# A change to a kernel

A Trainium2 kernel in raw Bass. Each change is traced through the code before it is run; then its result is given, and at the end why.

## The inputs

From the reference program:

~~~python
D_MODEL = 1024
BATCH = 1
SEQ = 256
DEPTH = 2
N_A_LAYERS = DEPTH // 2
N_B_LAYERS = DEPTH - N_A_LAYERS
EPS = 1e-6
NEG_INF = -1e30
GDN_QK_HEADS = 8
GDN_V_HEADS = 16
GDN_HEAD_DIM = 128
GDN_QK_DIM = GDN_QK_HEADS * GDN_HEAD_DIM
GDN_V_DIM = GDN_V_HEADS * GDN_HEAD_DIM
GDN_CONV_DIM = 2 * GDN_QK_DIM + GDN_V_DIM
GDN_IN_DIM = GDN_CONV_DIM + GDN_V_DIM + 2 * GDN_V_HEADS
GDN_CONV_WIDTH = 4
GDN_CHUNK = 64
SWA_Q_HEADS = 16
SWA_KV_HEADS = 4
SWA_GROUP = SWA_Q_HEADS // SWA_KV_HEADS
SWA_HEAD_DIM = 64
SWA_WINDOW = 128
SWA_BLOCK = 128
REL_BUCKETS = 32
REL_MAX_DISTANCE = 128
D_FF = 2816
FFN_CONV_WIDTH = 3
DEPTH_2 = 1
CHUNK = 64
Q_BLOCK = 128
GLA_HEADS = 4
GLA_DK = 128
GLA_DV = 256
GLA_LOWRANK = 16
GLA_GATE_TEMP = 16.0
MLA_HEADS = 8
MLA_Q_LORA = 384
MLA_KV_LORA = 256
MLA_NOPE = 128
MLA_ROPE = 64
MLA_V = 128
ROPE_THETA = 10000.0
D_FF_2 = ((8 * D_MODEL // 3 + 255) // 256) * 256
NORM_EPS = 1e-6
D_IN = sum(IN_SPLITS)
GLA_WIDTH = GLA_HEADS * GLA_DV
def setup_inputs(seed=0):
    out = dict(first_inputs(seed))
    for name, value in second_inputs(seed + 1).items():
        if name != "x":
            out[name + "_2"] = value
    return out
def setup_inputs(seed=0):
    import zlib
    import numpy as np
    out = dict(_drawn_inputs(seed))
    spreads = {}
    factors = {'kv_norm_w': 6.245,
     'b_norm_w': 8.0,
     'b_sinks': 15.092,
     'gla_norm_2': 27.816,
     'q_norm_2': 8.0,
     'kv_norm_2': 8.0,
     'b_gate_2': 8.0,
     'post_mix_norm_2': 3.307,
     'pre_ffn_norm_2': 3.408,
     'post_ffn_norm_2': 49.477,
     'b_a2_2': 3.87}
    for name, (base, spread) in spreads.items():
        noise = np.random.default_rng([zlib.crc32(name.encode()), seed]).standard_normal(out[name].shape)
        drawn = base * np.exp(spread * noise) if base else spread * noise
        out[name] = jnp.asarray(drawn.astype(out[name].dtype))
    for name, factor in factors.items():
        out[name] = (out[name] * factor).astype(out[name].dtype)
    return out
~~~

## The kernel

This version passes the check below. Parts that the changes do not touch are left out, as marked.

~~~python
from contextlib import ExitStack
import numpy as np
import concourse.bass as bass
from concourse import mybir
F32 = mybir.dt.float32
F32R = mybir.dt.float32r
I32 = mybir.dt.int32
ALU = mybir.AluOpType
ACT = mybir.ActivationFunctionType
AX = mybir.AxisListType
P = 128
SEQ, NT = 256, 2
D, KD = 1024, 8
UNIT = 1024
RING = 6
EPS = 1e-6
BIG = 1e30
VH = 16
QKH = 8
HD = 128
FF, NF = 2816, 22
AH, AHD = 16, 64
GH, GDV = 4, 256
MH = 8
QL, KVL = 384, 256
BANDX = 383
PLAN = [("ba", 1), ("qk", 16), ("z", 16), ("v", 16), ("wout", 16), ("ffn0", 3 * NF), ("kv", 4), ("wq", 8), ("wo", 8),
# ... lines 28 to 30 left out
BASE, _n = {}, 0
for _name, _count in PLAN:
    BASE[_name] = _n
    _n += _count
UNITS = _n
COLS = [("a_norm", 8), ("ffn0_norm", 8), ("kv_norm", 8), ("b_norm", 8), ("ffn1_norm", 8),
        ("pre_mix", 8), ("pre_ffn", 8), ("out_norm", 1), ("gla_norm", 2), ("q_norm", 3),
        ("kv2_norm", 2), ("conv_a", 32 * 4), ("conv0", 44 * 3), ("bias0", 44), ("conv1", 44 * 3),
        ("bias1", 44), ("final_col", 8), ("inv_freq", 1), ("rope_sign", 1), ("chunk_of", 2)]
COL, _n = {}, 0
for _name, _count in COLS:
    COL[_name] = _n
    _n += _count
NCOLS = _n
TABS = [("ident", 128), ("buckets", 384), ("ones", 128), ("tri", 128), ("future", 128),
        ("later", 128), ("chunk_mask", 384)]
TAB, _n = {}, 0
for _name, _count in TABS:
    TAB[_name] = _n
    _n += _count
NTABS = _n
# ... lines 52 to 58 stand in the diff
def build(nc, x, stream, cols, tabs, rows, w_a2, rel_table, positions, out, band_scratch):
    with ExitStack() as ctx:
        def sb(name, shape, dt=F32):
            return ctx.enter_context(nc.sbuf_tensor(name, shape, dt))
        def sem(name):
            return ctx.enter_context(nc.semaphore(name))
        def sems(stage, names):
            return Named(**{n: sem(f"{stage}_{n}") for n in names.split()})
        raw = sb("raw", [P, RING, UNIT])
        whi = sb("whi", [P, RING, UNIT], F32R)
        wlo = sb("wlo", [P, RING, UNIT], F32R)
        xhi = sb("xhi", [P, 16, SEQ], F32R)
        xlo = sb("xlo", [P, 16, SEQ], F32R)
        fhi = sb("fhi", [P, 4, SEQ], F32R)
# ... lines 73 to 78 left out
        cosT = sb("cosT", [P, SEQ])
        sinT = sb("sinT", [P, SEQ])
        small = sb("small", [P, 48])
        stat = sb("stat", [P, 72])
        AREA = 19900
        area = sb("area", [P, AREA])
        def carve(offset, *shape):
            n = int(np.prod(shape))
            assert offset + n <= AREA, (offset, n)
            v = area[:, offset:offset + n]
            if len(shape) == 2:
                v = v.rearrange("p (a b) -> p a b", a=shape[0])
            if len(shape) == 3:
                v = v.rearrange("p (a b c) -> p a b c", a=shape[0], b=shape[1])
            return v, offset + n
        ps = [ctx.enter_context(nc.psum_tensor(f"bank{b}", [P, 512], F32)) for b in range(6)]
# ... lines 95 to 99 left out
        def colv(name, i=0):
            c = COL[name] + i
            return col[:, c:c + 1] if isinstance(c, int) else col[:, bass.ds(c, 1)]
        ident, ones, tri = tabv("ident"), tabv("ones"), tabv("tri")
        landed = [sem(f"landed{s}") for s in range(RING)]
        hi_ready, lo_ready, unit_done = sem("hi_ready"), sem("lo_ready"), sem("unit_done")
        def load_unit(sp, n):
            if not n.first:
                sp.wait_ge(lo_ready, n.u - RING + 1)
            src = stream[n.u] if isinstance(n.u, int) else stream[bass.ds(n.u, 1)].rearrange("a p c -> p (a c)")
            sp.dma_start(raw[:, n.s, :], src).then_inc(landed[n.s], 16)
        def round_unit(act, n):
            act.wait_ge(landed[n.s], 16 * n.q + 16)
            if not n.first:
                act.wait_ge(unit_done, n.u - RING + 1)
            act.activation(whi[:, n.s, :], raw[:, n.s, :], ACT.Copy).then_inc(hi_ready, 1)
        def rest_of_unit(pool, n):
            pool.wait_ge(hi_ready, n.u + 1)
            pool.tensor_tensor(wlo[:, n.s, :], raw[:, n.s, :], whi[:, n.s, :].bitcast(F32),
                               ALU.subtract).then_inc(lo_ready, 1)
        def refill(act, n):
            k = n if isinstance(n, Named) else unit(n)
            if isinstance(k.u, int) and k.u + RING >= UNITS:
                return
            round_unit(act, Named(u=k.u + RING, q=k.q + 1, s=k.s, first=False))
# ... lines 125 to 128 left out
        def weights_still(pe, n, outs, kts, xs, split=None):
            pe.wait_ge(lo_ready, n.u + 1)
            i = 0
            for o in outs:
                for k in range(kts):
# ... lines 134 to 136 left out
                    mm = three(o, whi[:, n.s, w], wlo[:, n.s, w], xhi[:, xs + k, :], xlo[:, xs + k, :],
# ... lines 138 to 140 left out
        def tokens_still(pe, n, banks, slots, width, ah, al, first, last, halves_first=False, bank_done=None):
            pe.wait_ge(lo_ready, n.u + 1)
# ... lines 143 to 146 left out
            for t, h in order:
                tok = slice(t * P, t * P + P)
                for i, k in enumerate(slots):
                    w0 = (i * halves + h) * width
                    w = slice(w0, w0 + width)
                    mm = three(banks[t][h], ah[:, k, tok], al[:, k, tok], whi[:, n.s, w],
                               wlo[:, n.s, w], first and i == 0, last and i == len(slots) - 1)
# ... lines 154 to 156 left out
        def half_still(pe, n, h, slot, first, last=False):
            pe.wait_ge(lo_ready, n.u + 1)
            w = slice(h * 512, h * 512 + 512)
            for t in range(NT):
                tok = slice(t * P, t * P + P)
                mm = three(ACC[t][h], xhi[:, slot, tok], xlo[:, slot, tok], whi[:, n.s, w], wlo[:, n.s, w], first, last)
# ... lines 163 to 173 left out
        dve_link = chain(nc.vector, "dve_chain")
        act_link = chain(nc.scalar, "act_chain")
        root_tmp = sb("root_tmp", [P, 32])
        def inverse_root(dve, y, w, n, eps, tmp):
            dve_link(dve.tensor_scalar(w, w, 1.0 / n, eps, ALU.mult, ALU.add))
            dve_link(dve.tensor_scalar(y.bitcast(I32), w.bitcast(I32), -0.5, float(0x5F3759DF), ALU.mult, ALU.add))
# ... lines 180 to 183 left out
        def inverse_root_of_one(dve, y, w, n, eps, tmp, done=None):
            dve_link(dve.tensor_scalar(w, w, -0.5 / n, -0.5 * eps, ALU.mult, ALU.add))
            dve_link(dve.tensor_scalar(y.bitcast(I32), w.bitcast(I32), -0.5,
                                       float(0x5F3759DF - 0x400000 - 0x40000000), ALU.mult, ALU.add))
# ... lines 188 to 203 left out
        def weight_of(name, k):
            return 1.0 if name is None else colv(name, k % 2 if name == "gla_norm" else k)
# ... lines 206 to 219 left out
        def lo_of(dve, key, copy, k):
            name, slot = TURNS[key][copy]
            dve.wait_ge(TR.hi, split_of(key, copy)(k | 1))
            dve.scalar_tensor_tensor(xlo[:, slot + k, :], turn_bank(key, k // 2)[:, k % 2 * SEQ:k % 2 * SEQ + SEQ],
                                     weight_of(name, k), xhi[:, slot + k, :].bitcast(F32), ALU.mult,
                                     ALU.subtract).then_inc(TR.lo, 1)
# ... lines 226 to 237 left out
        def root_dve(dve, key, pad, done=None, first=None):
# ... lines 239 to 245 left out
            if first is not None:
                for t in range(NT):
                    c = root_of(first)[:, t:t + 1]
# ... lines 249 to 251 left out
            dve_link(dve.tensor_scalar(y.bitcast(I32), w.bitcast(I32), -0.5,
                                       float(0x5F3759DF - 0x400000 - 0x40000000), ALU.mult, ALU.add))
# ... lines 254 to 274 left out
        def raw_dve(dve, key, last_unit):
# ... lines 276 to 281 left out
            for k in range(KD):
# ... lines 283 to 291 left out
        def two_still(pe, key, units, outs):
            for half in range(2):
                turn_half(pe, key, half)
                for k in range(4 * half, 4 * half + 4):
                    pe.wait_ge(TR.lo, split_of(key)(k))
                    for n, o in zip(units, outs):
                        pe.wait_ge(lo_ready, n.u + 1)
                        w = slice(k * P, k * P + P)
                        mm = three(o, whi[:, n.s, w], wlo[:, n.s, w], xhi[:, k, :], xlo[:, k, :], k == 0, k == KD - 1)
                        if k == KD - 1:
# ... lines 302 to 308 left out
        FS = sems("ffn", "scaled first tap conv silu act hi lo")
        ffn_g, _o = carve(AREA - 6 * SEQ, 2, SEQ)
        ffn_v, _o = carve(_o, 2, SEQ)
        ffn_a, _o = carve(_o, 2, SEQ)
# ... lines 313 to 320 left out
        def ffn_pe(pe, f, conv):
            s, key, before = FS, FKEY[f], NF * f
            bank_free, per_tile = (s.conv, 2) if conv else (s.act, 1)
            def up(j, i):
                for half, what in enumerate(("gate", "val")):
                    if j >= 2:
                        pe.wait_ge(bank_free, per_tile * (before + j - 2) + 4 * per_tile * i + (half + 1 if conv else 1))
                    weights_still(pe, ffn_unit(f, j, i, what), [ps[4 + j % 2 * 2 + half][:, 0:SEQ]], KD, 0)
            def down(j, i, first=False, last=False):
                pe.wait_ge(s.lo, before + j + 4 * i + 1)
                p = j % 4
                tokens_still(pe, ffn_unit(f, j, i, "down"), ACC, [0], 512, fhi[:, p:p + 1, :],
                             flo[:, p:p + 1, :], first, last, last, RS.bank if last else None)
# ... lines 334 to 339 left out
            down(0, 0, first=True)
# ... lines 341 to 350 left out
            else:
                last_two = [ffn_unit(f, j, 0, "down") for j in (NF - 2, NF - 1)]
                for t in range(NT):
                    for h in range(2):
                        for j, n in zip((NF - 2, NF - 1), last_two):
                            pe.wait_ge(s.lo, before + j + 1)
                            pe.wait_ge(lo_ready, n.u + 1)
                            tok, w, p = slice(t * P, t * P + P), slice(h * 512, h * 512 + 512), j % 4
                            mm = three(ACC[t][h], fhi[:, p, tok], flo[:, p, tok], whi[:, n.s, w], wlo[:, n.s, w],
# ... lines 360 to 364 left out
        def ffn_act(act, f, conv):
            s, before = FS, NF * f
            def tile_of(j, i):
                tile, p = j + 4 * i, j % 2
                for half, (what, dst) in enumerate((("gate", ffn_g), ("val", ffn_v))):
# ... lines 370 to 375 left out
                    if conv:
                        act.activation(dst[:, p, :], src, ACT.Identity, bias=colv(f"bias{f}", tile + half * NF),
                                       scale=colv(f"conv{f}", 88 + tile + half * NF)).then_inc(s.first, 1)
                    elif half == 0:
                        act.activation(dst[:, p, :], src, ACT.Silu).then_inc(s.silu, 1)
# ... lines 381 to 401 left out
        def ffn_dve(dve, f, conv):
# ... lines 403 to 407 left out
            def tile_of(j, i):
                tile, p = j + 4 * i, j % 2
                if conv:
                    for half, (what, dst) in enumerate((("gate", ffn_g), ("val", ffn_v))):
                        src, y = ps[4 + p * 2 + half], dst[:, p, :]
                        nth = 2 * (before + tile) + half + 1
                        scaled(j, i, half, what)
                        dve.wait_ge(s.first, nth)
                        dve.scalar_tensor_tensor(y[:, 1:SEQ], src[:, 0:SEQ - 1],
                                                 colv(f"conv{f}", 44 + tile + half * NF), y[:, 1:SEQ],
                                                 ALU.mult, ALU.add).then_inc(s.tap, 1)
                        dve.wait_ge(s.tap, nth)
                        dve.scalar_tensor_tensor(y[:, 2:SEQ], src[:, 0:SEQ - 2],
                                                 colv(f"conv{f}", tile + half * NF), y[:, 2:SEQ],
# ... lines 422 to 434 left out
                dve.tensor_tensor(flo[:, j % 4, :], ffn_a[:, p, :], fhi[:, j % 4, :].bitcast(F32),
                                  ALU.subtract).then_inc(s.lo, 1)
# ... lines 437 to 442 left out
        CV = sems("conv", "root bcast root_copied scaled first tap conv silu square turned copied_k")
        GT = sems("gate", "copied ba rates exp absx logs g beta cum cum_copied masks")
        QK, _o = carve(0, 16, SEQ)
        ZS, _o = carve(_o, NT, VH * HD)
        MU, _o = carve(_o, 32, P)
        DA, _o = carve(_o, 32, P)
        cy, _o = carve(_o, 2, SEQ)
        csq, _o = carve(_o, P)
        cvt, _late = carve(_o, 2, SEQ)
        cba, _o = carve(_late, SEQ)
        outer = cba
        W, _o = carve(_o, 32, 32)
        K1, _o = carve(_o, QKH, P)
# ... lines 456 to 461 left out
        PM, _o = carve(_late + 512, 512)
        GO = (band[:, 0:256], carve(_o, 2 * P)[0])
        S1, VN_STATE, VN_OUT = sb("delta_state", [P, SEQ]), cosT, sinT
# ... lines 465 to 478 left out
        def gates_copy(act):
            act.wait_ge(unit_done, BASE["ba"] + 1)
# ... lines 481 to 487 left out
        def gates_act(act):
            act.wait_ge(GT.absx, 2)
            act.activation(gate_part(0), gs(BETA), ACT.Exp)
            act_link(act.activation(gs(TMP2), gs(TMP), ACT.Abs))
            act_link(act.activation(gs(TMP2), gs(TMP2), ACT.Exp, scale=-1.0))
            act.activation(gate_part(1), gs(TMP2), ACT.Ln, bias=ones[:, 0:1]).then_inc(GT.logs, 1)
        def gates_in_dve(dve):
            dve.wait_ge(GT.ba, 1)
# ... lines 496 to 515 left out
        def turn_block(pe, c):
            pe.wait_ge(CV.silu, c + 1)
            if c == 14:
                pe.wait_ge(CV.conv, 16)
            elif 3 <= c < 11:
                pe.wait_ge(CV.copied_k, c - 2)
            elif 11 <= c < 14:
                pe.wait_ge(CV.square, 2 * c - 4)
            for t in range(NT):
                mm = pe.transpose(turn_bank_of(c)[:, t * P:t * P + P], QK[:, c, t * P:t * P + P], ident)
            mm.then_inc(CV.turned, 1)
        def qk_pe(pe):
            weights_still(pe, unit(BASE["ba"]), [ps[0][:, 0:SEQ]], KD, 0, split_of("a"))
            for b in range(16):
                if b == 3:
                    pe.wait_ge(GT.copied, 1)
                if b >= 4:
                    pe.wait_ge(CV.conv, b - 3)
                weights_still(pe, unit(BASE["qk"] + b), [proj_bank(b)[:, 0:SEQ]], KD, 0)
                if b == 0:
                    pe.wait_ge(GT.copied, 1)
# ... lines 537 to 543 stand in the diff
                                       start=True, stop=True)
                    mm.then_inc(CV.bcast, 1)
                if b == 6:
                    pe.wait_ge(GT.g, 1)
                    pe.wait_ge(IN.tabs, 16)
                    pe.wait_ge(IN.rel, 16)
                    pe.wait_ge(IN.rel_row, 1)
                    pe.matmul(ps[7][0:16, 128:128 + BANDX], rel[0:33, :], tabv("buckets")[0:33, 0:BANDX], start=True,
                              stop=True).then_inc(IN.band_ps, 1)
                if b == 8:
                    pe.wait_ge(IN.band, 1)
# ... lines 555 to 561 stand in the diff
            bank = proj_bank(b)[:, 0:SEQ]
            dve.tensor_tensor(bank, bank, rbc[:], ALU.mult).then_inc(CV.scaled, 1)
        def conv_first(act, b):
            act.wait_ge(CV.scaled, b + 1)
            if b >= 2:
                act.wait_ge(CV.silu, b - 1)
            act.activation(cy[:, b % 2, :], proj_bank(b)[:, 0:SEQ], ACT.Copy,
                           scale=colv("conv_a", 96 + b)).then_inc(CV.first, 1)
        def conv_taps(dve, b):
            src, y = proj_bank(b), cy[:, b % 2, :]
            dve.wait_ge(CV.first, b + 1)
            for tap in (1, 2, 3):
                ins = dve.scalar_tensor_tensor(y[:, tap:SEQ], src[:, 0:SEQ - tap],
                                               colv("conv_a", (3 - tap) * 32 + b), y[:, tap:SEQ],
# ... lines 576 to 579 left out
        def conv_finish(act, b):
            act.wait_ge(CV.conv, b + 1)
            if b < 16:
                dst = QK[:, b, :]
            else:
                if b >= 18:
                    act.wait_ge(DN.v_turned, (b - 18) // 2 + 1)
                dst = cvt[:, b % 2, :]
            act.activation(dst, cy[:, b % 2, :], ACT.Silu).then_inc(CV.silu, 1)
        def sum_squares(act, b):
            act.wait_ge(CV.turned, b + 1)
            for t in range(NT):
                if b or t:
                    act.wait_ge(CV.square, 2 * b + t)
                c = SSQ * 32 + t * 16 + b
                act.activation(csq, turn_bank_of(b)[:, t * P:t * P + P], ACT.Square,
                               accum_out=gsc[:, c:c + 1]).then_inc(CV.square, 1)
# ... lines 597 to 602 stand in the diff
                if b >= 3:
                    sum_squares(act, b - 3)
            conv_finish(act, 15)
        def roots(dve, part, y, w, tmp):
            dve_link(dve.tensor_scalar(w, part, 1.0, EPS, ALU.mult, ALU.add))
            dve_link(dve.tensor_scalar(y.bitcast(I32), w.bitcast(I32), -0.5, float(0x5F3759DF), ALU.mult, ALU.add))
            for _ in range(3):
                dve_link(dve.tensor_tensor(tmp, y, w, ALU.mult))
                dve_link(dve.scalar_tensor_tensor(tmp, tmp, -0.5, y, ALU.mult, ALU.mult))
                dve_link(dve.scalar_tensor_tensor(y, tmp, 1.5, y, ALU.add, ALU.mult))
        def scratch(bank, i, n=16):
            return bank[:, i * 32:i * 32 + n].rearrange("p (t g) -> p t g", t=NT)
        def key_roots(dve):
# ... lines 616 to 627 left out
        def query_roots(dve):
# ... lines 629 to 632 left out
            dve_link(dve.tensor_scalar(y, y, float(HD) ** -0.5, None, ALU.mult))
# ... lines 634 to 638 left out
        def qk_dve(dve):
            dve.wait_ge(CV.root_copied, 1)
            conv_scaled(dve, 0)
            for b in range(16):
# ... lines 643 to 654 left out
                if b == 11:
                    dve.wait_ge(GT.cum, 1)
                    dve_link(dve.tensor_copy(gsc[:, GC * 32:GC * 32 + 32], ps[7][:, 0:32]))
                    dve.tensor_tensor(gsc[:, DEC * 32:DEC * 32 + 32], ps[7][:, 32:64],
                                      gsc[:, GC * 32:GC * 32 + 32], ALU.subtract)
# ... lines 660 to 693 left out
        def z_pe(pe):
            for u in range(16):
# ... lines 696 to 706 left out
                if u == 0:
                    turn_block(pe, 14)
                    turn_block(pe, 15)
# ... lines 710 to 801 left out
        def delta_pe(pe):
            def v_half(c, half):
                n = unit(BASE["v"] + c)
                if half == 0:
# ... lines 806 to 811 left out
                    pe.wait_ge(lo_ready, n.u + 1)
                for k in range(4 * half, 4 * half + 4):
                    w = slice(k * P, k * P + P)
                    mm = three(proj_bank(16 + c)[:, 0:SEQ], whi[:, n.s, w], wlo[:, n.s, w], xhi[:, k, :], xlo[:, k, :],
                               k == 0, k == KD - 1)
                if half:
                    mm.then_inc(unit_done, 1)
            def wout_half(k, t):
                n, tok = unit(BASE["wout"] + k), slice(t * P, t * P + P)
                pe.wait_ge(lo_ready, n.u + 1)
                pe.wait_ge(DN.lo, k // 2 + 1)
                s = slot_of(k)
                for h in range(2):
                    w = slice(h * 512, h * 512 + 512)
                    mm = three(ACC[t][h], xhi[:, s, tok], xlo[:, s, tok], whi[:, n.s, w], wlo[:, n.s, w], k == 0, False)
# ... lines 827 to 942 left out
        def delta_act(act):
            def first_values(g):
                act.wait_ge(DN.vn1p, g + 1)
                for i, dst in ((V1D, VN_STATE), (RK2B, VN_OUT)):
                    for r in range(2):
                        ins = act.activation(dst[:, r * P:r * P + P], ps[4][:, r * P:r * P + P], ACT.Copy,
# ... lines 949 to 982 left out
            def split(g):
# ... lines 984 to 987 left out
                act.activation(xhi[:, s:s + 2, :].rearrange("p a b -> p (a b)"), o_bank(g)[:], ACT.Copy,
                               scale=colv("out_norm")).then_inc(DN.hi, 1)
# ... lines 990 to 1018 left out
        def delta_dve(dve):
# ... lines 1020 to 1032 left out
            def root_out(g):
# ... lines 1034 to 1042 left out
                dve_link(dve.tensor_scalar(y.bitcast(I32), w.bitcast(I32), -0.5,
                                           float(0x5F3759DF - 0x400000 - 0x40000000), ALU.mult, ALU.add))
# ... lines 1045 to 1064 left out
            def split(g):
                dve.wait_ge(DN.hi, g + 1)
                s = slot_of(2 * g)
                dve.scalar_tensor_tensor(xlo[:, s:s + 2, :].rearrange("p a b -> p (a b)"), o_bank(g)[:], colv("out_norm"),
                                         xhi[:, s:s + 2, :].rearrange("p a b -> p (a b)").bitcast(F32),
                                         ALU.mult, ALU.subtract).then_inc(DN.lo, 1)
            def tile_copy(q, i):
                dve.wait_ge(DN.tile, 6 * q + (0, 1, 2, 3, 0, 4, 0, 5)[i] + 1)
                ms = slice(8 * q, 8 * q + 8)
                def copy(dst, rows, cols, n):
                    src = ps[0][rows, cols].rearrange("p (m c) -> p m c", c=n)
                    dve.tensor_copy(dst, src).then_inc(DN.tile_copied, 1)
# ... lines 1077 to 1095 left out
        BW = 2 * P + 2
        bias_, _o = carve(0, AH, BW)
        QT, _o = carve(_o, 8, SEQ)
        KT, _o = carve(_o, 2, SEQ + 1)
        VN = carve(_o, NT, 4 * P)[0].rearrange("p t (g c) -> p t g c", g=4)
        AO = [carve(8192 + 256 * i, NT, P)[0] for i in range(2)]
        SP = [carve(10240 + 772 * i, 2, 386)[0] for i in range(2)]
        PT, _o = carve(10240 + 1544, 2, 384)
        row_b_a2, _o = carve(15872, 512)
        row_final, _o = carve(_o, D)
# ... lines 1106 to 1112 left out
        AT = sems("attn", "scores maxed exps turned pt_copied outs normed rows hi lo")
        def swa_load(act):
            act.wait_ge(IN.band_out, 16)
            for first, dst in ((P, 1), (0, P + 2)):
                skewed = bass.AP(tensor=band_scratch.tensor, offset=band_scratch.offset + P - 1 + first,
                                 ap=[[BANDX, P], [P * 384, AH], [1, P]])
                act.dma_start(bias_[:, :, dst:dst + P], skewed).then_inc(SW.bias, 16)
            act.dma_start(posi, positions.broadcast_to([P, SEQ])).then_inc(IN.pos, 16)
            act.dma_start(row_final, rows["final"].broadcast_to([P, D])).then_inc(SW.row_final, 16)
            act.dma_start(row_b_a2, rows["b_a2"].broadcast_to([P, 512])).then_inc(SW.row_b, 16)
        def swa_pe(pe):
            two_still(pe, "b", [unit(BASE["kv"] + b) for b in range(2)], [ps[b][:, 0:SEQ] for b in range(2)])
            bcast_root(pe, "b", "b", ps[3])
            for t in range(NT):
                if t:
                    pe.wait_ge(RS.copied, RAW["b"] + 1)
                for k in range(KD):
                    n, w, tok = unit(BASE["kv"] + 2 + k // 4), slice(k % 4 * SEQ, k % 4 * SEQ + SEQ), slice(t * P, t * P + P)
                    pe.wait_ge(lo_ready, n.u + 1)
                    mm = three(ps[2 + t][:, 0:SEQ], xhi[:, k, tok], xlo[:, k, tok], whi[:, n.s, w], wlo[:, n.s, w],
                               k == 0, k == KD - 1)
# ... lines 1134 to 1146 left out
            def weights_turn(b):
                pe.wait_ge(AT.exps, b + 1)
                if b:
                    pe.wait_ge(AT.pt_copied, b)
# ... lines 1151 to 1154 left out
            def values(b):
                pe.wait_ge(AT.pt_copied, b + 1)
# ... lines 1157 to 1175 left out
            def wo_half(k, t):
                n, tok = unit(BASE["wo"] + k), slice(t * P, t * P + P)
                pe.wait_ge(lo_ready, n.u + 1)
                pe.wait_ge(AT.lo, k + 1)
                for h in range(2):
                    w = slice(h * 512, h * 512 + 512)
                    mm = three(ACC[t][h], xhi[:, k, tok], xlo[:, k, tok], whi[:, n.s, w], wlo[:, n.s, w], k == 0, False)
                if t:
                    mm.then_inc(unit_done, 1)
            for n in range(15):
                if n < 8:
                    pe.wait_ge(SW.copied, n + 1)
                    weights_still(pe, unit(BASE["wq"] + n), [ps[n % 2][:, 0:SEQ]], KD, 8)
# ... lines 1189 to 1202 left out
            tokens_still(pe, unit(BASE["wo"] + 7), ACC, [7], 512, xhi, xlo, False, True, True, RS.bank)
        def swa_act(act):
# ... lines 1205 to 1221 left out
                        ins = act.activation(SP[b % 2][:, r, own], SP[b % 2][:, r, own], ACT.Exp,
                                             bias=att(0, AH)[:, 2 * b + r, t:t + 1], accum_out=att(1, AH)[:, 2 * b + r, t:t + 1])
                ins.then_inc(AT.exps, 1)
            def pt_copies(b):
                act.wait_ge(AT.turned, b + 1)
                if b:
                    act.wait_ge(AT.outs, b)
                for r in range(2):
                    ins = act.activation(PT[:, r, :], ps[6 + r][:, 0:384], ACT.Copy)
                ins.then_inc(AT.pt_copied, 1)
            def split(b):
                act.wait_ge(AT.rows, b + 1)
                act.activation(xhi[:, b, :], swa_bank(b)[:, SEQ:512], ACT.Copy).then_inc(AT.hi, 1)
# ... lines 1235 to 1250 stand in the diff
            for c in (0, P + 1):
                ins = dve.tensor_copy(bias_[:, :, c:c + 1], small[:, 32:48].unsqueeze(2))
            ins.then_inc(SW.cleared, 1)
        def swa_dve(dve):
            dve.wait_ge(RS.copied, RAW["b"] + 1)
            dve.wait_ge(SW.cleared, 1)
            for b in range(2):
# ... lines 1258 to 1264 stand in the diff
                                         ALU.mult).then_inc(SW.copied, 1)
            def maxima(b):
                dve.wait_ge(AT.scores, b + 1)
                if b >= 2:
                    dve.wait_ge(AT.turned, b - 1)
                for r in range(2):
                    for t, own in enumerate((slice(0, P + 1), slice(P + 1, 386))):
                        j = 2 * b + r
                        ins = dve.tensor_tensor_reduce(SP[b % 2][:, r, own], ps[4 + r][:, own],
                                                       bias_[:, j, t:t + (P + 1, SEQ + 1)[t]], 1.0, -BIG, ALU.add, ALU.max,
                                                       accum_out=att(2, AH)[:, j, t:t + 1])
                dve_link(ins)
                own = slice(2 * b, 2 * b + 2)
# ... lines 1278 to 1281 left out
                dve_link(dve.reciprocal(att(3, AH)[:, own, :], att(1, AH)[:, own, :]))
                dve.wait_ge(AT.outs, b + 1)
                if b >= 2:
                    dve.wait_ge(AT.rows, b - 1)
                for t in range(NT):
                    ins = dve.tensor_tensor(AO[b % 2][:, t, :].rearrange("p (h c) -> p h c", h=2),
                                            swa_bank(b)[:, t * P:t * P + P].rearrange("p (h c) -> p h c", h=2),
                                            att(3, AH)[:, own, t:t + 1].broadcast_to([P, 2, AHD]), ALU.mult)
                ins.then_inc(AT.normed, 1)
            def split(b):
                dve.wait_ge(AT.hi, b + 1)
                dve.tensor_tensor(xlo[:, b, :], swa_bank(b)[:, SEQ:512], xhi[:, b, :].bitcast(F32), ALU.subtract).then_inc(AT.lo, 1)
            dve.wait_ge(SW.bias, 32)
# ... lines 1295 to 1305 stand in the diff
                  "c_squares c_ready c_turned c_hi c_lo gates_in sigmoid kv state o o_squares gated uq_copied up_copied "
                  "keys_turned roped ogla_bank ya_used omla_half mixed")
        GV, _o = carve(0, NT, D)
        GK, _o = carve(_o, NT, 512)
        GQT, _o = carve(_o, GH, SEQ)
        LA, _s1 = carve(_o, NT, 512)
        ST, _o = carve(_o, 2, GH * GDV)
        GG, _o = carve(_o, NT, D)
        GA, _o = carve(_o, NT, D)
        GB, _o = carve(_o, NT, D)
        OG, _t = carve(_o, NT, D)
        LT, _t = carve(_o, NT, 512)
        LX, _t = carve(_t, NT, 512)
        CQ, _o = carve(_t, NT, QL)
        CKV, _o = carve(_o, NT, KVL)
        XB, _o = carve(_o, SEQ)
# ... lines 1322 to 1339 left out
        def block2_pe(pe):
# ... lines 1341 to 1350 left out
            weights_still(pe, unit(BASE["x"]), [ps[4][:, 0:SEQ]], KD, 0)
            for h in range(GH):
# ... lines 1353 to 1356 left out
                weights_still(pe, unit(BASE["gq"] + h), [ps[(5, 6, 7, 4)[h]][:, 0:SEQ]], KD, 0)
# ... lines 1358 to 1453 left out
            def values(h):
                pe.wait_ge(AT.pt_copied, 8 + h + 1)
# ... lines 1456 to 1466 left out
            def weights_turn(h):
                pe.wait_ge(AT.exps, 8 + h + 1)
                if h:
                    pe.wait_ge(AT.pt_copied, 8 + h)
# ... lines 1471 to 1493 left out
            for k in range(2, KD):
                pe.wait_ge(AT.lo, 8 + k + 1)
                mm = half_still(pe, unit(BASE["omla"] + k), 0, 8 + k, False, k == KD - 1)
            mm.then_inc(MX.omla_half, 1)
            for k in range(2, KD):
                half_still(pe, unit(BASE["omla"] + k), 1, 8 + k, False, k == KD - 1).then_inc(unit_done, 1)
# ... lines 1500 to 1507 left out
            for k in range(4, KD):
                pe.wait_ge(TR.lo, split_of("mixed")(k))
                tokens_still(pe, unit(BASE["w2"] + k), ACC, [k], 512, xhi, xlo, False, k == KD - 1,
                             k == KD - 1, RS.bank if k == KD - 1 else None)
            keep_clock(pe, ps[7], POST_WAIT)
            ffn_pe(pe, 2, False)
        def block2_act(act):
            def copy(last, dst, bank, func=ACT.Copy, scale=1.0, done=MX.copied):
                act.wait_ge(unit_done, last + 1)
                act.activation(dst, bank, func, scale=scale).then_inc(done, 1)
# ... lines 1518 to 1531 left out
            for name, n, dst, b0, width in (("cq", 4, CQ, 0, QL), ("ckv", 2, CKV, 2, KVL)):
                for k in range(n - 1):
                    refill(act, BASE[name] + k)
                for t in range(NT):
                    copy(BASE[name] + n - 1, dst[:, t, :], ps[b0 + t][:, 0:width], scale=r[:, t:t + 1])
# ... lines 1537 to 1551 left out
            def chunk(c):
# ... lines 1553 to 1557 left out
                dst, func = {"gk": (GK, ACT.Copy), "gv": (GV, ACT.Copy), "gg": (GG, ACT.Silu)}.get(name[:-1], (None, None))
                if dst is not None:
                    for t in range(NT):
                        copy(last, dst[:, t, half:half + 512], ps[c % 2 * 2 + t][:], func, scale=r[:, t:t + 1])
# ... lines 1562 to 1571 left out
            for n, (bank, name, ks, slot) in enumerate(((4, "q_norm", (0, 1), 8), (5, "q_norm", (2,), 10),
                                                        (6, "kv2_norm", (0, 1), 11))):
                act.wait_ge(MX.c_turned, n + 1)
                for i, k in enumerate(ks):
                    act.activation(xhi[:, slot + i, :], ps[bank][:, i * SEQ:i * SEQ + SEQ], ACT.Copy,
                                   scale=colv(name, k)).then_inc(MX.c_hi, 1)
# ... lines 1578 to 1600 left out
            for k in range(4, KD):
# ... lines 1602 to 1623 left out
            def pt_copy(h):
# ... lines 1625 to 1627 left out
                act.activation(LP, ps[5][:, 0:384], ACT.Copy).then_inc(AT.pt_copied, 1)
# ... lines 1629 to 1638 left out
            for k in range(2, KD):
# ... lines 1640 to 1643 left out
            for i in range(4, KD):
                hi_of(act, "mixed", 0, i)
            for k in range(KD - 1):
# ... lines 1647 to 1663 left out
        def block2_dve(dve):
            raw_dve(dve, "mix", BASE["cq"] - 1)
            root_dve(dve, "final", ps[7])
            root_dve(dve, "mix", ps[7], first="final")
# ... lines 1668 to 1671 left out
            for h in range(GH):
                dve.wait_ge(unit_done, BASE["gq"] + h + 1)
                dve.scalar_tensor_tensor(GQT[:, h, :], ps[(5, 6, 7, 4)[h]][:, 0:SEQ], float(P) ** -0.5, rbc[:],
# ... lines 1675 to 1681 left out
            dve.scalar_tensor_tensor(LA, LA, 0.0, LT, ALU.min, ALU.subtract).then_inc(MX.la, 1)
# ... lines 1683 to 1696 left out
            dve.tensor_tensor(KP[64:P, 1], XB[64:P], cosT[64:P], ALU.mult)
            for a, b in ((64, 96), (96, 64)):
                ins = dve.tensor_tensor(kpart[a:a + 32], XB[b:b + 32], sinT[b:b + 32], ALU.mult)
            dve_link(ins)
            dve_link(dve.tensor_tensor(KP[64:P, 1], KP[64:P, 1], kpart[64:P], ALU.subtract))
            dve.tensor_copy(KP[0:64, 0], KP[64:P, 1]).then_inc(MX.keys_turned, 1)
            n = 0
            for bank, name, ks, slot in ((4, "q_norm", (0, 1), 8), (5, "q_norm", (2,), 10), (6, "kv2_norm", (0, 1), 11)):
                n += len(ks)
                dve.wait_ge(MX.c_hi, n)
                for i, k in enumerate(ks):
                    dve.scalar_tensor_tensor(xlo[:, slot + i, :], ps[bank][:, i * SEQ:i * SEQ + SEQ], colv(name, k),
                                             xhi[:, slot + i, :].bitcast(F32), ALU.mult, ALU.subtract).then_inc(MX.c_lo, 1)
# ... lines 1710 to 1733 left out
            def gated(t):
# ... lines 1735 to 1738 left out
                dve_link(dve.tensor_scalar(y.bitcast(I32), w.bitcast(I32), -0.5,
                                           float(0x5F3759DF - 0x400000 - 0x40000000), ALU.mult, ALU.add))
# ... lines 1741 to 1749 left out
            def rotated(i):
# ... lines 1751 to 1753 left out
                for a, b in ((0, 32), (32, 0), (64, 96), (96, 64)):
                    dve.scalar_tensor_tensor(part[a:a + 32, own], src[b:b + 32], 192.0 ** -0.5,
                                             sinT[b:b + 32].unsqueeze(1).broadcast_to([32, 2, SEQ]), ALU.mult, ALU.mult)
                dve.scalar_tensor_tensor(QP[:, own], src, 192.0 ** -0.5, cosT[:].unsqueeze(1).broadcast_to([P, 2, SEQ]),
# ... lines 1758 to 1775 left out
            for k in range(4, KD):
# ... lines 1777 to 1780 left out
            dve.tensor_tensor(QP, QP, part, ALU.subtract).then_inc(MX.roped, 1)
# ... lines 1782 to 1801 left out
            def split(h):
                dve.wait_ge(AT.hi, 8 + h + 1)
                dve.tensor_tensor(xlo[:, 8 + h, :], ps[6 + h % 2][:, SEQ:512], xhi[:, 8 + h, :].bitcast(F32),
                                  ALU.subtract).then_inc(AT.lo, 1)
            for n in range(11):
                if n == 7:
                    dve.wait_ge(MX.sigmoid, 1)
                    for i, (t, h, cols) in enumerate(HALVES):
                        if i < 3:
                            dve.wait_ge(MX.ogla_bank, i + 1)
                        else:
                            dve.wait_ge(unit_done, BASE["ogla"] + KD)
# ... lines 1814 to 1818 left out
            for half in range(2):
                if half == 0:
                    dve.wait_ge(MX.omla_half, 1)
                else:
                    dve.wait_ge(unit_done, BASE["omla"] + KD)
# ... lines 1824 to 1849 left out
            for k in range(KD):
                lo_of(dve, "ffn2", 0, k)
            root_dve(dve, "ffn2", ps[1], RS.root)
            ffn_dve(dve, 2, False)
            dve.wait_ge(MX.row_ffn, 16)
            base = 8 * NORMS["post_ffn"]
            for t in range(NT):
                r, w, tmp = stat[:, base + 4 + t:base + 5 + t], ps[4][:, t:t + 1], ps[4][:, 2 + t:3 + t]
                weighted("post_ffn", 2 * t, row_ffn, HALVES)
                dve.wait_ge(squares, 4 * NORMS["post_ffn"] + 2 * t + 2)
                dve_link(dve.tensor_tensor(w, stat[:, base + 2 * t:base + 2 * t + 1],
                                           stat[:, base + 2 * t + 1:base + 2 * t + 2], ALU.add))
                inverse_root_of_one(dve, r, w, D, EPS, tmp)
                add_scaled(2 * t, "post_ffn", HALVES, rescaled)
                weighted("post_ffn", 2 * t + 1, row_ffn, HALVES)
# ... lines 1865 to 1872 stand in the diff
            sp.dma_start(resid[:, 1, :], x[P:SEQ, :]).then_inc(IN.x1, 16)
        def load_parameters(act):
            act.dma_start(tab[:, 0:P], tabs[:, 0:P]).then_inc(IN.ident, 16)
            act.dma_start(col[:], cols).then_inc(IN.cols, 16)
            act.dma_start(small[:], rows["small"].broadcast_to([P, 48])).then_inc(IN.small, 16)
            act.dma_start(tab[:, P:NTABS], tabs[:, P:NTABS]).then_inc(IN.tabs, 16)
            act.dma_start(rel[0:32, :], rel_table).then_inc(IN.rel, 16)
        def band_out(act):
            act.wait_ge(IN.band, 1)
            act.dma_start(band_scratch, band[0:16, :].unsqueeze(1).broadcast_to([16, P, 384])).then_inc(IN.band_out, 16)
        def rope_act(act):
            for n, dst in enumerate((sinT, cosT)):
                act.wait_ge(IN.angle, n + 1)
                act.activation(dst[:], dst[:], ACT.Sin).then_inc(IN.sin, 1)
        def start_pe(pe):
            pe.wait_ge(IN.warm, 1)
            for _ in range(WARM):
                pe.matmul(ps[3][:, 0:384], band[:, 0:P], band[:], start=True, stop=True)
            pe.wait_ge(IN.ident, 16)
            for t, landed_x in enumerate((IN.x0, IN.x1)):
                pe.wait_ge(landed_x, 16)
                for pair in range(4):
                    for k in (2 * pair, 2 * pair + 1):
                        c = k % 2 * SEQ + t * P
                        mm = pe.transpose(ps[4 + pair][:, c:c + P], resid[:, t, k * P:k * P + P], ident)
                    if t:
                        mm.then_inc(TR.turned, 1)
        def start_act(act):
            load_parameters(act)
            act.wait_ge(IN.warm, 2)
            act.activation(root_tmp[:, 1:2], root_tmp[:, 0:1], ACT.Exp)
            def squares_of_token_tile(t):
# ... lines 1905 to 1937 stand in the diff
                              ALU.mult).then_inc(IN.mixed_col, 1)
            for k in range(KD):
                lo_of(dve, "a", 0, k)
# ... lines 1941 to 1968 stand in the diff
                    load_unit(sp, unit(k, i))
            for k in range(UNITS // RING * RING, UNITS):
                load_unit(sp, unit(k))
            for n, (t, h, cols) in enumerate(HALVES):
                sp.wait_ge(rescaled, 4 + n + 1)
                sp.dma_start(out[t * P:t * P + P, cols], resid[:, t, cols]).then_inc(out_done, 16)
            sp.wait_ge(out_done, 16 * len(HALVES))
# ... lines 1976 to 1982 stand in the diff
                    rest_of_unit(pool, unit(k, i))
            pool.wait_ge(SW.row_final, 16)
            for n, (t, h, cols) in enumerate(BANKS):
                pool.wait_ge(RS.added, 4 * RAW["mix"] + n + 1)
                pool.tensor_tensor(scr[:, t, cols], resid[:, t, cols], row_final[:, cols], ALU.mult).then_inc(RS.weighted, 1)
            with pool.Fori(mid, UNITS // RING) as i:
                for k in range(RING):
                    rest_of_unit(pool, unit(k, i))
            for k in range(UNITS // RING * RING, UNITS):
                rest_of_unit(pool, unit(k))
        @block.scalar
        def _(act):
            start_act(act)
# ... lines 1996 to 2006 left out
            for k in range(KD):
# ... lines 2008 to 2026 left out
        def _(dve):
# ... lines 2028 to 2037 left out
            for k in range(KD):
# ... lines 2039 to 2044 left out
def t5_buckets(dist):
    n = np.maximum(dist, 0)
    nf = np.maximum(n, 1).astype(np.float32)
    scale = np.float32(np.log(128 / 16))
    large = 16 + (np.log(nf / np.float32(16)) / scale * np.float32(16)).astype(np.int32)
    return np.where(n < 16, n, np.minimum(large, 31))
def tables():
# ... lines 2052 to 2061 left out
    return np.concatenate([t[name].astype(np.float32) for name, _ in TABS], 1)
# ... lines 2063 to 2077 left out
def lay_out(a):
# ... lines 2079 to 2086 left out
    wx = np.concatenate([ga, np.zeros((D, 48), np.float32), kpe], 1)
# ... lines 2088 to 2092 left out
    parts = {
        "ba": still(w_ba),
# ... lines 2095 to 2097 left out
        "wq": still(f["b_w_q"][0][:, perm]), "wo": moving(f["b_w_o"][0][perm], 1, D),
# ... lines 2099 to 2115 left out
    inv_freq = (1.0 / (10000.0 ** (np.arange(0, 64, 2, dtype=np.float32) / np.float32(64)))).astype(np.float32)
    c = {
# ... lines 2118 to 2125 left out
        "inv_freq": inv_freq[i % 32][:, None], "rope_sign": np.where(i % 64 < 32, -1.0, 1.0)[:, None],
        "chunk_of": np.stack([i // 64 == 0, i // 64 == 1], 1),
    }
    cols = np.concatenate([c[name].astype(np.float32) for name, _ in COLS], 1)
# ... lines 2130 to 2150 left out
~~~

## The check

Each version is built for the chip and then run in the instruction-level simulator with its race detector on. The run must end, and the outputs must be finite and agree with the reference within bounds. A version can fail by a data race, a semaphore race, a deadlock, NaN or inf, wrong values, a read of memory that it has not written, or a refusal by the build. The simulator fills memory that was never written with NaN and refuses most reads of bytes that still belong to an earlier tile.

## Change 1, to the kernel above

~~~diff
--- before.py
+++ after.py
@@ -52,7 +52,7 @@
 class Named(dict):
     def __getattr__(self, name):
         return self[name]
-WARM, POST_WAIT = 6, 28
+WARM, POST_WAIT = 4, 28
 def unit(k, i=0):
     return Named(u=k + RING * i, q=k // RING + i, s=k % RING,
                            first=isinstance(i, int) and k + RING * i < RING)
@@ -537,7 +537,6 @@
                     for t in range(NT):
                         mm = pe.transpose(ps[7][:, t * 32:t * 32 + 32], cba[0:32, t * P:t * P + P], ident[0:32, 0:32])
                     mm.then_inc(GT.ba, 1)
-                if b == 1:
                     pe.wait_ge(CV.root, 1)
                     for t in range(NT):
                         mm = pe.matmul(ps[6][:, t * P:t * P + P], root_of("a")[:, t:t + 1].broadcast_to([P, P]), ident,
@@ -555,7 +554,9 @@
                     pe.matmul(ps[7][:, 0:32], tri, gsc[:, G * 32:G * 32 + 32], start=True, stop=True)
                     pe.matmul(ps[7][:, 32:64], ones, gsc[:, G * 32:G * 32 + 32], start=True,
                               stop=True).then_inc(GT.cum, 1)
-                if b >= 2:
+                if b == 3:
+                    turn_block(pe, 0)
+                if b >= 3:
                     turn_block(pe, b - 2)
         def conv_scaled(dve, b):
             dve.wait_ge(unit_done, (BASE["qk"] + b if b < 16 else BASE["v"] + b - 16) + 1)
@@ -597,6 +598,9 @@
         def qk_act(act):
             for b in range(16):
                 conv_first(act, b)
+                if b == 0:
+                    round_unit(act, unit(5))
+                    refill(act, BASE["ba"])
                 if b >= 1:
                     conv_finish(act, b - 1)
                 refill(act, BASE["qk"] + b)
@@ -1235,16 +1239,16 @@
             for n in range(12):
                 if n < 8:
                     refill(act, BASE["wq"] + n)
-                if n == 0:
-                    rope_act(act)
                 for lag, stage in ((4, split), (1, exps), (2, pt_copies)):
                     if 0 <= n - lag < 8:
                         stage(n - lag)
                 if n >= 10:
                     for k in (2 * n - 20, 2 * n - 19):
                         refill(act, BASE["wo"] + k)
-            for k in range(4, KD - 1):
+            for k in range(4, 6):
                 refill(act, BASE["wo"] + k)
+            rope_act(act)
+            refill(act, BASE["wo"] + 6)
         def swa_clear(dve):
             dve.memset(VN, 0.0)
             dve.memset(KT[:, :, P:P + 1], 0.0)
@@ -1258,7 +1262,6 @@
                 dve.wait_ge(unit_done, BASE["kv"] + b + 1)
                 dve.tensor_tensor(KT[:, b, P + 1:], ps[b][:, 0:P], rbc[:, 0:P], ALU.mult)
                 dve.tensor_tensor(KT[:, b, 0:P], ps[b][:, P:SEQ], rbc[:, P:SEQ], ALU.mult).then_inc(SW.copied, 1)
-            rope_angle(dve, 0)
             def queries(b):
                 dve.wait_ge(unit_done, BASE["wq"] + b + 1)
                 dve.scalar_tensor_tensor(QT[:, b, :], ps[b % 2][:, 0:SEQ], AHD ** -0.5, rbc[:], ALU.mult,
@@ -1295,11 +1298,11 @@
             for n in range(12):
                 if n < 8:
                     queries(n)
-                if n == 0:
-                    rope_angle(dve, 1)
                 for lag, stage in ((1, maxima), (3, normalise), (4, split)):
                     if 0 <= n - lag < 8:
                         stage(n - lag)
+            dve.wait_ge(AT.pt_copied, 8)
+            rope_angles(dve)
             dve.wait_ge(IN.sin, 1)
             dve.tensor_scalar(sinT[:], sinT[:], colv("rope_sign"), None, ALU.mult).then_inc(IN.rope, 1)
         MX = sems("mix", "w_a2 row_gate row_post row_ffn copied fed la_made la_x la_ln la suffix decays kdec "
@@ -1865,8 +1868,7 @@
                 add_scaled(2 * t + 1, "post_ffn", HALVES, rescaled)
         IN = sems("in", "tabs ident cols small pos rel x0 x1 band_ps band band_out sin warm rel_row rope angle mixed_col")
         rel = sb("rel", [P, 16])
-        ang, _o = carve(12288, SEQ)
-        turns, _o = carve(_o, SEQ)
+        turns, _o = carve(12288, SEQ)
         posi = area[:, _o:_o + SEQ].bitcast(I32)
         def load_x(sp):
             sp.dma_start(resid[:, 0, :], x[0:P, :]).then_inc(IN.x0, 16)
@@ -1905,33 +1907,33 @@
                 for n, (tile, h, cols) in enumerate(BANKS):
                     if tile == t:
                         square(act, "a", n, resid[:, t, cols], scr[:, t, cols])
+            round_unit(act, unit(0))
             act.wait_ge(IN.x0, 16)
             squares_of_token_tile(0)
-            round_unit(act, unit(0))
             act.wait_ge(IN.cols, 16)
             for k in range(4):
                 hi_of(act, "a", 0, k)
             round_unit(act, unit(1))
             for k in range(4, KD):
                 hi_of(act, "a", 0, k)
+            round_unit(act, unit(2))
             act.wait_ge(IN.x1, 16)
             squares_of_token_tile(1)
-            round_unit(act, unit(2))
+            round_unit(act, unit(3))
             act.wait_ge(IN.small, 16)
             act.activation(small[:, 16:32], small[:, 16:32], ACT.Exp).then_inc(GT.rates, 1)
-            round_unit(act, unit(3))
             gates_copy(act)
             masks(act)
             round_unit(act, unit(4))
-            gates_act(act)
-            round_unit(act, unit(5))
             act.wait_ge(CV.bcast, 1)
             act.activation(rbc[:], ps[6][:, 0:SEQ], ACT.Copy).then_inc(CV.root_copied, 1)
-            refill(act, BASE["ba"])
+            gates_act(act)
         def start_dve(dve):
             dve.memset(band[:], 0.0).then_inc(IN.warm, 1)
             dve.memset(root_tmp[:], 0.0).then_inc(IN.warm, 1)
             dve.memset(rel[32:33, :], -BIG).then_inc(IN.rel_row, 1)
+            dve.wait_ge(hi_ready, 1)
+            dve.tensor_tensor(wlo[:, 0, :], raw[:, 0, :], whi[:, 0, :].bitcast(F32), ALU.subtract).then_inc(lo_ready, 1)
             dve.wait_ge(IN.cols, 16)
             c = COL["pre_mix"]
             dve.tensor_tensor(col[:, c:c + 8], col[:, c:c + 8], col[:, COL["final_col"]:COL["final_col"] + 8],
@@ -1941,28 +1943,30 @@
             dve.wait_ge(TR.lo, TB["a"].split + 4)
             root_dve(dve, "a", ps[5], CV.root)
             gates_in_dve(dve)
-        def rope_angle(dve, n):
-            if n == 0:
-                dve.wait_ge(IN.pos, 16)
-                dve_link(dve.tensor_copy(ang, posi))
-                dve_link(dve.tensor_scalar(ang, ang, colv("inv_freq"), None, ALU.mult))
+        def rope_angles(dve):
+            ang, first, rest = ps[4][:, 0:SEQ], ps[5][:, 0:SEQ], ps[6][:, 0:SEQ]
             c1, c2 = 6.28125, float(np.float32(int((2 * np.pi - 6.28125) * 2 ** 20) / 2 ** 20))
             c3 = float(2 * np.pi - c1 - c2)
-            magic = 1.5 * 2.0 ** 23
-            dst, quarter = ((sinT, 0.0), (cosT, 0.25))[n]
-            dve_link(dve.tensor_scalar(turns, ang, float(0.5 / np.pi), quarter, ALU.mult, ALU.add))
-            dve_link(dve.tensor_scalar(turns, turns, magic, -magic, ALU.add, ALU.add))
-            dve_link(dve.scalar_tensor_tensor(dst[:], turns, -c1, ang, ALU.mult, ALU.add))
-            dve_link(dve.scalar_tensor_tensor(dst[:], turns, -c2, dst[:], ALU.mult, ALU.add))
-            dve_link(dve.scalar_tensor_tensor(dst[:], turns, -c3, dst[:], ALU.mult, ALU.add))
-            dve_link(dve.tensor_scalar(dst[:], dst[:], quarter * 2 * np.pi, float(np.float32(3.1415925)), ALU.add, ALU.min))
-            dve.tensor_scalar(dst[:], dst[:], -float(np.float32(3.1415925)), None, ALU.max).then_inc(IN.angle, 1)
+            magic, limit = 1.5 * 2.0 ** 23, float(np.float32(3.1415925))
+            dve.wait_ge(IN.pos, 16)
+            dve_link(dve.tensor_copy(ang, posi))
+            dve_link(dve.tensor_scalar(ang, ang, colv("inv_freq"), None, ALU.mult))
+            for dst, quarter in ((sinT, 0.0), (cosT, 0.25)):
+                dve_link(dve.tensor_scalar(first, ang, float(0.5 / np.pi), quarter, ALU.mult, ALU.add))
+                dve_link(dve.tensor_scalar(turns, first, magic, -magic, ALU.add, ALU.add))
+                dve_link(dve.scalar_tensor_tensor(rest, turns, -c1, ang, ALU.mult, ALU.add))
+                dve_link(dve.scalar_tensor_tensor(rest, turns, -c2, rest, ALU.mult, ALU.add))
+                dve_link(dve.scalar_tensor_tensor(rest, turns, -c3, rest, ALU.mult, ALU.add))
+                dve_link(dve.tensor_scalar(rest, rest, quarter * 2 * np.pi, limit, ALU.add, ALU.min))
+                dve.tensor_scalar(dst[:], rest, -limit, None, ALU.max).then_inc(IN.angle, 1)
+                dve.wait_ge(IN.angle, 1 if quarter == 0.0 else 2)
         out_done = sem("out_done")
         block = ctx.enter_context(nc.Block())
         @block.sync
         def _(sp):
+            load_unit(sp, unit(0))
             load_x(sp)
-            for k in range(RING):
+            for k in range(1, RING):
                 load_unit(sp, unit(k))
             with sp.Fori(1, UNITS // RING) as i:
                 for k in range(RING):
@@ -1976,7 +1980,8 @@
         @block.gpsimd
         def _(pool):
             mid = BASE["cq"] // RING + 1
-            for k in range(RING):
+            pool.wait_ge(lo_ready, 1)
+            for k in range(1, RING):
                 rest_of_unit(pool, unit(k))
             with pool.Fori(1, mid) as i:
                 for k in range(RING):
~~~

### Trace

1. The hunks in order.
- `WARM` goes from 6 to 4, so there are fewer warm-up matmuls into ps[3].
- `qk_pe`: the root broadcast into ps[6] moves from trip b=1 to b=0, and turn_block(0) moves from b=2 to b=3.
- `qk_act`: `round_unit(act, unit(5))` and `refill(act, BASE["ba"])` now follow conv_first(0).
- `swa_act`: `rope_act` moves from n=0 to after the loop, between the wo refills.
- `swa_dve`: the two `rope_angle` calls leave. `rope_angles` comes after the loop, behind AT.pt_copied 8.
- Area: `ang` is gone, `turns` is at 12288, and `posi` follows it.
- `start_act` is reordered; `start_dve` makes wlo slot 0 and increments lo_ready.
- `rope_angles` uses ps[4], ps[5], ps[6] and `turns`.
- SP loads unit 0 before x. Pool skips unit 0 and waits for lo_ready 1.

2. Can the two producers of lo_ready be confused? DVE runs `dve.wait_ge(hi_ready, 1)`, subtracts into wlo[:, 0] and brings lo_ready to 1. Pool begins with `pool.wait_ge(lo_ready, 1)`, and only then does units 1 to 5, taking it from 2 to 6. Value 1 can come only from DVE, and every later value contains it. The operands raw, whi and wlo are all 128-partition SBUF operands from partition 0, so the two inputs start in one quadrant. Nothing is ambiguous here.

3. Is slot 0 reused safely? SP loads unit 6 into raw slot 0 after lo_ready reaches 6-6+1 = 1, which is DVE's completion. ACT writes whi slot 0 for unit 6 after unit_done 1, and PE's unit 0 waited for lo_ready 1. Pool's wlo write for unit 6 waits for hi_ready 7, behind that same ACT write. All three are ordered.

4. Does hi_ready still count units in order? ACT rounds 0, 1, 2, 3, 4 in `start_act`, then 5, then 6 (refill of ba), then refill(qk+0) is unit 7. The order is kept.

5. Startup deadlock? PE at b=0 finishes unit 1, transposes cba, raises GT.ba and waits for CV.root. DVE raises CV.root in root_dve, before gates_in_dve, needing only the squares and splits that ACT did earlier. ACT's gates_copy needs unit_done 1. ACT then waits for CV.bcast, which PE issues after CV.root, copies rbc, and runs gates_act behind GT.absx. DVE's gates_in_dve needs GT.ba, already raised by then. conv_first(0) needs CV.scaled 1, so root_copied and unit_done 2. Unit 5 is first needed at b=4, which also waits for CV.conv 1. No circle shows.

6. turn_block at b=3: block 0 needs CV.silu 1 and block 1 needs CV.silu 2. ACT gives the second at its b=2, after conv_first(2), which needs unit 3 (trip b=2 of PE). sum_squares(0) at ACT b=3 needs CV.turned 1, and conv_first(3) before it needs unit 4, which PE has issued ahead of the transposes. This progresses. The bodies of proj_bank and turn_bank_of are left out; the transpose count per block is unchanged.

7. The early broadcast into ps[6]: old contents there are the transposed x. CV.root follows DVE's lo_of calls, and ba's matmuls already waited on the split. The wait is the same one as at b=1.

8. Now the moved rope. Before n=0 is left, the old code had consumed posi; the moved code reads it after the whole attention loop. What lives at its bytes in between?
- bias_ is 16*258 = 4128, so 0..4128.
- QT ends at 6176, KT at 6690, VN at 7714.
- AO is 8192..8704.
- SP is 10240..11784.
- PT is `carve(10240 + 1544, 2, 384)`: 11784 + 768, so 11784..12552.
- turns is 12288..12544.
- posi is `area[:, _o:_o + SEQ]` with _o = 12544, so 12544..12800.
PT and posi share 12544..12552, eight columns. In the old layout posi started at 12800, clear of PT.

9. Is that overlap really written? `act.activation(PT[:, r, :], ps[6 + r][:, 0:384], ACT.Copy)` for r=1 covers 12168..12552, all 384 columns. This happens for b=0 through 7, from loop trip n=2 to n=9. So PT[:, 1, 376:384] is posi[:, 0:8].

10. Is the posi DMA ordered against those copies? It is issued by `act.dma_start(posi, positions.broadcast_to([P, SEQ])).then_inc(IN.pos, 16)` in swa_load. Issuing from ACT does not mean it has landed; the Trainium skill's DMA page says completion is not FIFO per issuing engine and that only the full completion count shows the data has landed. The printed wait on IN.pos is `dve.wait_ge(IN.pos, 16)` in rope_angles, which comes after `dve.wait_ge(AT.pt_copied, 8)`, hence after every PT write. Before copy 0 ACT waits only for AT.turned, whose chain runs through exps, DVE's maxima and `dve.wait_ge(SW.bias, 32)`. SW.bias is raised by the two bias DMAs, not by this one. The DMA's write and the ACT write of eight shared columns are therefore unordered. PE's values(b) reads of PT also touch them.

11. Even in a run where the DMA lands first, the copies destroy positions 0 to 7: posi then holds fp32 attention weights read as int32, and 1.0 would read as about 1.07e9. The rotations of those eight tokens would be wrong but bounded by the min/max clamp before Sin.

12. Turns over PT's 12288..12544: does PE's values(7) still read them? DVE's normalise(7) waits for AT.outs 8 inside the loop, and split(7) follows, so values(7) is done. Likewise ps[4], ps[5] and ps[6] are past their scores and copies (AT.pt_copied 8). That closes on the printed lines; some bodies there are left out.

13. Operands of rope_angles: each DVE instruction takes at most one PSUM tensor input? `scalar_tensor_tensor(rest, turns, -c1, ang, ...)` has turns in SBUF and ang in PSUM; the next has turns and rest. That is why turns stayed in SBUF. The PSUM writes are fp32. Legal.

14. Late hang? ACT reaches rope_act after refills wo+4 and wo+5; DVE needs AT.hi 8, given within ACT's loop. IN.angle 1 and 2 come without waiting on IN.sin. It moves on.

15. Weighing: startup and semaphores hold. The eight-column overlap of posi with PT is certain, and gives an unordered DMA write against ACT writes and PE reads during attention. The corrupted positions are a second consequence, met only later at rope. The forecast is a data race reported first, with wrong values as the alternative should the detector take the DMA as ordered.

Verdict before the run: it fails with a data race (chance of passing: 4 in 100).

### Result

The version failed with a data race.

~~~text
RaceCondition: Single-core race (core 0)
WRITE(area) without proper synchronization with prior op WRITE(area) that updates in_pos to 16, but this WRITE only waited on in_pos >= 0. The prior op is SDMA packets on HWDGE queue of Activation (qActDynamicHW) engines 0,1,2,3,4,5,6,7,8,9,10,11,12,13,14,15 (#8 on engine 0).
Prior Instruction I-1102 : ACT DMACopy out=[dt.int32@area_set+12544:[[19900, 128], [1, 256]]] in=[dt.int32@in_positions_set:[[0, 128], [1, 256]]] queue=qActDynamicHW mode=Copy oob_is_err=True cce_op=AluOpType.bypass single_packet=False ant_dge_precooked=True  update:S[in_pos]+=16
Current Instruction I-1581 : ACT Activation out=[dt.float32@area_set+12168:[[19900, 128], [1, 384]]] in=[dt.float32@solve_set+512:[[1024, 128], [1, 384]], 0, 1, 0] func=ActivationFunctionType.Copy  update:S[attn_pt_copied]++1
~~~

## Trying a fix

Steps 8 to 10 found this fault: I-1102 is the posi DMA at 12544, I-1581 the PT copy at 12168 of 384 columns; in_pos is never waited for. Dropping `ang` lowered posi; a repair must clear 12552, and the former address 12800 does so.

~~~diff
--- before.py
+++ after.py
@@ -1869,5 +1869,5 @@
         IN = sems("in", "tabs ident cols small pos rel x0 x1 band_ps band band_out sin warm rel_row rope angle mixed_col")
         rel = sb("rel", [P, 16])
-        turns, _o = carve(12288, SEQ)
+        turns, _o = carve(12544, SEQ)
         posi = area[:, _o:_o + SEQ].bitcast(I32)
         def load_x(sp):
~~~

`turns` takes 12544..12800 and posi 12800..13056, the addresses both had before the change, so the DMA no longer meets PT. `turns` still shares eight columns with PT, but DVE writes it only after AT.pt_copied 8 and, through normalise(7), AT.outs 8. No space is added. What remains is a fault hidden in the startup order or in the banks of `rope_angles`, where left-out lines matter; the printed waits look sufficient. Chance of passing: 84 in 100.

The patched version passed the check.

The run confirms the address cure: `posi` at 12800 clears `PT`, which ends at 12552. It was not run on a chip, and no run tested the startup hunks alone. Nothing of the change is given up; eight columns of `turns` still lie over `PT`, ordered by waits. The cause's "in_pos is never waited for" is false: `dve.wait_ge(IN.pos, 16)` stands in `rope_angles`, after the copies. Its "a repair must clear 12552" is stricter than the rule: a `posi` DMA issued only after the last read of `PT` would also keep the two apart.

## Why change 1 failed

By the Trainium skill's DMA page, a DMA's data is known to have landed only at its full completion count. Before the change separate bytes kept `posi` from `PT`.

A chip would be harmed. Unless the DMA lands only after the last read of `PT`, one owner loses its data: late DMA bytes spoil attention weights in `PT`, or a `PT` copy replaces the positions that `rope_angles` reads afterwards (not run).

The trace in hindsight. The forecast of a data race was right. Steps 8 to 10 decided it and hold: the end of `PT`, the copy of all its columns, and the wait on IN.pos that comes too late.

Steps 6 and 12 rest partly on left-out lines (`proj_bank`, `turn_bank_of`, `swa_bank`, and the part of `values` that reads `PT` and raises AT.outs). Step 12's "That closes on the printed lines" therefore says too much, and the order of the patched `turns` after the reads of `PT` rests on the same left-out part of `values`. The failing run stopped at the race, before `rope_angles`, and does not settle step 12. The patched version keeps the lines of step 6 and the banks of step 12 and passed the check, which settles nothing about the chip. Its `turns` still covers columns 12544 to 12551 of `PT`, so the pass bears on step 12's ordering there, though not at 12288 to 12543, from which `turns` has moved.

To carry over. When a carve is added, removed or resized, recompute the address of every view carved after it and compare it with the buffers live between that view's first write and its last read. When that read moves later, the span grows. Any other use of bytes that a DMA fills must be ordered before the DMA's write or after the last read of its data; a wait on the DMA's semaphore before another write orders the two writes but does not keep the data.
